# A change to a kernel

A Trainium2 kernel in Tile. Each change is traced through the code before it is run; then its result is given, and at the end why.

## The reference

~~~python
import numpy as np
def setup_inputs():
    batch, seq, hidden, n_experts, expert_hidden = 16, 512, 512, 8, 2048
    return {
        "x": np.random.randn(batch, seq, hidden).astype(np.float32),
        "router_logits": np.random.randn(batch, seq, n_experts).astype(np.float32),
        "expert_weights": np.random.randn(n_experts, hidden, expert_hidden).astype(np.float32),
    }
def reference(x: np.ndarray, router_logits: np.ndarray,
              expert_weights: np.ndarray) -> np.ndarray:
    logits_max = np.max(router_logits, axis=-1, keepdims=True)
    probs = np.exp(router_logits - logits_max)
    probs = probs / np.sum(probs, axis=-1, keepdims=True)
    batch, seq, hidden = x.shape
    n_experts = expert_weights.shape[0]
    expert_hidden = expert_weights.shape[2]
    output = np.zeros((batch, seq, expert_hidden), dtype=np.float32)
    for e in range(n_experts):
        expert_out = np.matmul(x, expert_weights[e])
        output += probs[:, :, e:e+1] * expert_out
    return output.astype(np.float32)
import numpy as _np_drawn
_drawn = setup_inputs
def setup_inputs():
    _np_drawn.random.seed(117245765)
    return _drawn()
~~~

## The kernel

This version passes the check below.

~~~python
from collections import deque
from contextlib import ExitStack, contextmanager
import concourse.bass as bass
import concourse.tile as tile
from concourse import bass_utils, mybir
from concourse.bass import ds, ts
from concourse._compat import with_exitstack
@with_exitstack
def kernel_body(
    ctx: ExitStack,
    tc: tile.TileContext,
    x: bass.AP,
    router_logits: bass.AP,
    expert_weights: bass.AP,
    out: bass.AP,
):
    nc = tc.nc
    P = 128
    f16 = mybir.dt.float16
    f32 = mybir.dt.float32
    ADD, SUB, MUL = mybir.AluOpType.add, mybir.AluOpType.subtract, mybir.AluOpType.mult
    AX = mybir.AxisListType.X
    B, S, H = x.shape
    E, _, EH = expert_weights.shape
    T = B * S
    C = H // P
    HE = E // 2
    NB = 512
    NH = EH // 2
    WARM = 10
    HQ = 256
    NHQ = T // HQ
    NI = NHQ // 2
    assert E == 8 and C == 4 and NH == 2 * NB
    x_f = x.flatten_outer_dims()
    out_f = out.flatten_outer_dims()
    dram = ctx.enter_context(tc.tile_pool(name="dram", bufs=1, space=bass.MemoryType.DRAM))
    wpool = ctx.enter_context(tc.tile_pool(name="wpool", bufs=15))
    zpool = ctx.enter_context(tc.tile_pool(name="zpool", bufs=8))
    spool = ctx.enter_context(tc.tile_pool(name="spool", bufs=3))
    xpool = ctx.enter_context(tc.tile_pool(name="xpool", bufs=10))
    hpool = ctx.enter_context(tc.tile_pool(name="hpool", bufs=12))
    cpool = ctx.enter_context(tc.tile_pool(name="cpool", bufs=1))
    K8 = 2 * C
    BLOCKS = ((0, 0), (1, 0), (0, 1), (1, 1))
    def h_tile(shape, dtype):
        return hpool.tile(shape, dtype, name="h", tag="h")
    def half():
        return h_tile([P, NB], f32)
    tiny = cpool.tile([P, 1], f32, name="tiny")
    nc.vector.memset(tiny, 0.0)
    nc.scalar.activation(out=tiny, in_=tiny, func=mybir.ActivationFunctionType.Exp)
    with tc.tile_pool(name="psum0", bufs=1, space=bass.MemoryType.PSUM) as psum0:
        zero = h_tile([P, NB], f16)
        nc.vector.memset(zero, 0.0)
        every = psum0.tile([P, 8, NB], f32, name="every")
        for i in range(WARM):
            nc.tensor.matmul(every[:, i % 8, :], zero[:, 0:P], zero, start=True, stop=True)
    psum = ctx.enter_context(tc.tile_pool(name="psum", bufs=6, space=bass.MemoryType.PSUM))
    last = {}
    ordered = [False]
    def note(i):
        last[i.ins.engine] = i.ins
        if ordered[0]:
            tc.keep_in_program_order(i)
    def dve(i):
        last[i.ins.engine] = i.ins
        tc.keep_in_program_order(i)
    act = dve
    def tt(o, a, b, op):
        dve(nc.vector.tensor_tensor(out=o, in0=a, in1=b, op=op))
    @contextmanager
    def behind():
        with ExitStack() as stack:
            for i in list(last.values()):
                stack.enter_context(tc.issue_after(i))
            yield
    def sp(o, i):
        note(nc.sync.dma_start(out=o, in_=i))
    def pool(o, i, **how):
        note(nc.gpsimd.dma_start(out=o, in_=i, **how))
    def bank():
        return psum.tile([P, NB], f32, name="ps", tag="ps")
    def bank2():
        return psum.tile([P, NB], f32, name="pt", tag="pt", bufs=2)
    def mm(ps, z, w, start, stop):
        note(nc.tensor.matmul(ps, z, w, start=start, stop=stop, skip_group_check=True))
    stored = {}
    def new_w():
        return wpool.tile([P, K8, NB], f16, name="w", tag="w")
    def new_u():
        return zpool.tile([P, K8, HQ], f16, name="u", tag="u", bufs=1)
    def new_z():
        return zpool.tile([P, K8, HQ], f16, name="z", tag="z")
    def cast_w(q, kn, e, t, parts=1):
        k, n = kn
        for c in range(0, C, C // parts):
            pool(t[:, ds(c, C // parts), :],
                 expert_weights[(q // 10 - 1) * HE + 2 * k + e, ds(c * P, C * P // parts),
                                ds((q % 10 - 1) * NH + n * NB, NB)].rearrange("(c p) n -> p c n", p=P))
    def cast_block(q, kn, t=None, parts=1):
        t = new_w() if t is None else t
        for e in range(2):
            cast_w(q, kn, e, t[:, ds(e * C, C), :], parts if e == 0 else 1)
        return t
    def kept_w(what, kn):
        if (what, kn) not in stored:
            stored[what, kn] = dram.tile([P, K8, NB], f16, name="wd")
        return stored[what, kn]
    def fetch_w(what, kn):
        t = new_w()
        note(nc.scalar.dma_start(out=t, in_=stored[what, kn]))
        return t
    def inner_sums(b, t7=None):
        w = {1: b[0, 0], 2: b[1, 0], 3: b[1, 1], 7: t7 or b[0, 1]}
        def step(p, x, y):
            if p not in w:
                w[p] = new_w()
            tt(w[p], x, y, SUB)
        return w, {5: lambda: step(5, b[0, 1], b[0, 0]), 6: lambda: step(6, b[1, 1], w[5]),
                   4: lambda: step(4, b[1, 0], w[6]), 7: lambda: step(7, b[1, 1], b[0, 1])}
    def third_sums(w):
        t = new_w().rearrange("p (s c) (h n) -> p s c h n", s=2, h=2)
        t = {5: t[:, 0, :, 0], 6: t[:, 0, :, 1], 7: t[:, 1, :, 0], 4: t[:, 1, :, 1]}
        b = w.rearrange("p (k c) (h n) -> p k c h n", k=2, h=2)
        tt(t[5], b[:, 0, :, 1], b[:, 0, :, 0], SUB)
        tt(t[6], b[:, 1, :, 1], t[5], SUB)
        tt(t[7], b[:, 1, :, 1], b[:, 0, :, 1], SUB)
        tt(t[4], b[:, 1, :, 0], t[6], SUB)
        return {**t, 1: b[:, 0, :, 0], 2: b[:, 1, :, 0], 3: b[:, 1, :, 1]}
    def softmax(lg, J, pf):
        mx = h_tile([P, J], f32)
        dve(nc.vector.tensor_reduce(out=mx, in_=lg, axis=AX, op=mybir.AluOpType.max))
        tt(lg, lg, mx.unsqueeze(2).to_broadcast([P, J, E]), SUB)
        nc.scalar.activation(out=lg, in_=lg, func=mybir.ActivationFunctionType.Exp)
        sm = h_tile([P, J], f32)
        dve(nc.vector.tensor_reduce(out=sm, in_=lg, axis=AX, op=ADD))
        dve(nc.vector.reciprocal(out=sm, in_=sm))
        n = pf.shape[1]
        tt(pf, lg.rearrange("p j e -> p e j")[:, 0:n], sm.unsqueeze(1).to_broadcast([P, n, J]), MUL)
        return pf
    lg_f = router_logits.flatten_outer_dims()
    P1, P2, PQ = 0, HE, 2 * HE
    xs0 = new_w()
    ROWS = ("(p j) h -> p j h", "(j p) h -> p j h")
    def cast_x(j):
        pool(xs0[:, ds(j, 2), :], x_f[ds(j * HQ, HQ), :].rearrange(ROWS[j // 4], p=P))
    def load_lg0(t):
        rows = lg_f.rearrange("(q h) e -> q h e", h=2 * HQ)[ds(2 * t, 2), 0:HQ]
        tile_ = lg0[t].rearrange("p (q j) e -> p q j e", j=2)
        if t == 0:
            sp(tile_, rows.rearrange("q (p j) e -> p q j e", p=P))
        else:
            for q in range(2):
                sp(tile_[:, q], rows[q].rearrange("(j p) e -> p j e", p=P))
    lg0 = [cpool.tile([P, 4, E], f32, name=f"lg0_{t}") for t in range(2)]
    load_lg0(0)
    cast_x(0)
    cast_x(2)
    ident = cpool.tile([P, P], f16, name="ident")
    nc.vector.memset(ident, 1.0)
    nc.gpsimd.affine_select(out=ident, in_=ident, compare_op=mybir.AluOpType.is_equal, fill=0.0, base=0,
                            pattern=[[-1, P]], channel_multiplier=1)
    b11 = {kn: new_w() for kn in BLOCKS}
    with behind():
        for kn in BLOCKS[:3]:
            cast_block(11, kn, b11[kn], 2 if kn == (0, 0) else 1)
    cast_x(4)
    cast_x(6)
    cast_block(11, BLOCKS[3], b11[BLOCKS[3]])
    def early_p(t):
        if t == 0:
            return softmax(lg0[t], 4, cpool.tile([P, HE, 4], f16, name="ph0"))
        pf = softmax(lg0[t], 4, cpool.tile([P, HE, 4], f32, name="pf0"))
        odd = pf.rearrange("p e (q j) -> p e q j", j=2)[:, :, :, 1]
        tt(odd[:, 0:2], odd[:, 0:2], odd[:, 2:4], ADD)
        ph = cpool.tile([P, HE, 4], f16, name="ph1")
        dve(nc.vector.tensor_copy(ph, pf))
        return ph
    def diag(p):
        d = h_tile([P, 4, P], f16)
        tt(d, ident.unsqueeze(1).to_broadcast([P, 4, P]), p.to_broadcast([P, 4, P]), MUL)
        return d
    def evacuate(o, ps, i):
        if i % 2:
            act(nc.scalar.copy(o, ps))
        else:
            dve(nc.vector.tensor_copy(o, ps))
    z0 = [zpool.tile([P, HE, C, P], f16, name="z", tag="z") for j in range(4)]
    ph0 = [early_p(0)]
    def diag_e(e):
        return diag(ph0[0][:, e].unsqueeze(2))
    def early_z0(e, d):
        for j in range(4):
            ps = bank()
            for c in range(C):
                mm(ps[:, ds(c * P, P)], xs0[:, j, ds(c * P, P)], d[:, j], c == 0, c == C - 1)
            evacuate(z0[j][:, e], ps.rearrange("p (c t) -> p c t", c=C), j)
    ones = cpool.tile([P, P], f16, name="ones")
    nc.vector.memset(ones, 1.0)
    xp1 = [[xpool.tile([P, C, HQ], f16, name=name, tag="x") for name in ("xT", "pT")] for t in range(2)]
    def diag_j(j):
        return diag(ph0[1][:, :, ds(j % 4, 1)])
    def early_xp1(j, d):
        t, rows = j // 2 - 2, ds(j % 2 * P, P)
        ps = (bank, bank2)[j % 2]()
        for c in range(C):
            mm(ps[:, ds(c * P, P)], xs0[:, j, ds(c * P, P)], ident, c == 0, c == C - 1)
        evacuate(xp1[t][0][:, :, rows], ps.rearrange("p (c t) -> p c t", c=C), 0)
        ps = (bank, bank2)[j % 2]()
        mm(ps, ones, d.rearrange("p e t -> p (e t)"), True, True)
        evacuate(xp1[t][1][:, :, rows], ps.rearrange("p (e t) -> p e t", e=HE), 1)
    R = 4
    J = HQ // R
    p_dram = dram.tile([NHQ, 3 * HE, HQ], f16, name="p_dram")
    lg_v = lg_f.rearrange("(h r j) e -> r h j e", r=R, j=J)
    lg_all = h_tile([P, J, E], f32)
    def load_logits():
        dve(nc.vector.memset(lg_all[:, 0, 0:1], 0.0))
        dve(nc.vector.memset(lg0[1][:, 0, 0:1], 0.0))
        load_lg0(1)
        for r in range(R):
            sp(lg_all[ds(r * NHQ, NHQ)], lg_v[r])
    def softmax_of_all():
        pf = softmax(lg_all, J, h_tile([P, E, J], f32))
        pq = h_tile([P, HE, J], f32)
        tt(pq, pf[:, 0:HE], pf[:, HE:E], ADD)
        low = ds(P // 2, P // 2)
        pv = pf.rearrange("p (s e) j -> p s e j", s=2)[low]
        tt(pv[:, :, 0:2], pv[:, :, 0:2], pv[:, :, 2:4], ADD)
        tt(pq[low, 0:2], pq[low, 0:2], pq[low, 2:4], ADD)
        ph = h_tile([P, 3 * HE, J], f16)
        act(nc.scalar.copy(ph[:, 0:E], pf))
        act(nc.scalar.copy(ph[:, E:], pq))
        for r in range(R):
            sp(p_dram[:, :, ds(r * J, J)], ph[ds(r * NHQ, NHQ)])
    kept = [dram.tile([2, HQ, NB], f32, name=f"kept_{i}") for i in range(NI)]
    ds_ = [diag_e(0), diag_e(1)]
    early_z0(0, ds_[0])
    ds_.append(diag_e(2))
    load_logits()
    early_z0(1, ds_[1])
    for n in range(2):
        ps = [bank2() if n == 0 and j < 2 else bank() for j in range(4)]
        for e in range(HE):
            if n == 0 and e < 2:
                early_z0(e + 2, ds_[e + 2])
                if e == 0:
                    ds_.append(diag_e(3))
            if n == 0 and e == 2:
                ph0.append(early_p(1))
                ds_ = [diag_j(j) for j in range(4, 8)]
                softmax_of_all()
                w, sums = inner_sums(b11, new_w())
                third = {1: third_sums(w[1])}
            for c in range(C):
                for j in range(4):
                    mm(ps[j], z0[j][:, e, c], b11[e // 2, n][:, e % 2 * C + c, :],
                       e + c == 0, e == HE - 1 and c == C - 1)
            if n == 1:
                for j in ((4, 5), (6, 7), (), ())[e]:
                    early_xp1(j, ds_[j - 4])
                if e == 0:
                    sums[5]()
                elif e == 1:
                    third[5] = third_sums(w[5])
        for j in range(4):
            o = half()
            act(nc.scalar.copy(o, ps[j]))
            sp(kept[j // 2][n].rearrange("(p j) m -> j p m", j=2)[j % 2], o)
    ordered[0] = True
    SLOT = 1.73
    STEPS = (1, 5, 6, 2, 7, 3, 4)
    HP = HQ // 2
    LAG = 0.3
    queue = deque()
    clock = {"pe": 0.0, "dve": 0.0}
    class Task:
        def __init__(self, cost, make):
            self.cost, self.make, self.done = cost, make, False
        def run(self):
            self.done = True
            clock["dve"] += self.cost
            self.make()
    def flush(task):
        while task is not None and not task.done:
            queue.popleft().run()
    def need(task):
        if task is not None and not task.done:
            flush(task)
            clock["pe"] = max(clock["pe"], clock["dve"])
    def later(cost, make, first=False):
        t = Task(cost, make)
        (queue.appendleft if first else queue.append)(t)
        return t
    def slack(slot=SLOT, lag=LAG):
        clock["dve"] = max(clock["dve"], clock["pe"])
        clock["pe"] += slot
        while queue and clock["dve"] < clock["pe"] - lag:
            queue.popleft().run()
    def evacuated(cost=0.69):
        clock["dve"] = max(clock["dve"], clock["pe"]) + cost
    x_dram = {}
    class XBlock:
        by_hook = False
        def __init__(self, h, tile_=None):
            self.h, self.t, self.xs, self.new = h, tile_, None, tile_ is not None
        def begin(self):
            if self.t is None and self.h in x_dram:
                self.t = xpool.tile([P, C, HQ], f16, name="xT", tag="x")
                sp(self.t, x_dram[self.h])
            elif self.t is None:
                self.xs = xpool.tile([P, HQ // P, H], f16, name="xs", tag="x")
                pool(self.xs, x_f[ds(self.h * HQ, HQ), :].rearrange("(j p) h -> p j h", p=P))
        def finish(self):
            if self.xs is not None:
                self.t = xpool.tile([P, C, HQ], f16, name="xT", tag="x")
                for j in range(HQ // P):
                    note(nc.sync.dma_start_transpose(out=self.t[:, :, ds(j * P, P)], in_=self.xs[:, j, :]))
                self.xs, self.new = None, True
        def store(self):
            if self.new:
                x_dram[self.h] = dram.tile([P, C, HQ], f16, name=f"x_{self.h}")
                sp(x_dram[self.h], self.t)
                self.new = False
    class PBlock:
        by_hook = False
        def __init__(self, h, first, tile_=None):
            self.h, self.first, self.t = h, first, tile_
        def begin(self):
            if self.t is None:
                self.t = xpool.tile([P, HE, HQ], f16, name="pT", tag="x")
                sp(self.t, p_dram[self.h, ds(self.first, HE), :].partition_broadcast(P))
        def finish(self):
            pass
        store = finish
    def times(z, k, xb, pb):
        tt(z.rearrange("p (e c) t -> p e c t", e=2), xb.t.unsqueeze(1).to_broadcast([P, 2, C, HQ]),
           pb.t[:, ds(2 * k, 2)].unsqueeze(2).to_broadcast([P, 2, C, HQ]), MUL)
    class Left:
        def __init__(self, xb, pb, less=None, of=None, kept=None):
            self.xb, self.pb, self.less, self.of, self.kept = xb, pb, less, of, kept
            self.t, self.task, self.s2, self.i = [None, None], {}, None, None
        def make(self, k):
            if self.of is not None:
                need(self.of.task[k])
            t = self.t[k] = new_z()
            times(t, k, self.xb, self.pb)
            if self.less is not None:
                u = new_u()
                times(u, k, *self.less)
                tt(t, t, u, SUB)
            if self.of is not None:
                tt(t, self.of.t[k], t, SUB)
            if self.kept is not None:
                tt(t, t, self.kept.t[:, ds(k * K8, K8), :], SUB)
        def queue_make(self, k):
            cost = 1.22 + (2.45 if self.less is not None else 0) + (0 if self.of is None and self.kept is None else 1.23)
            self.task[k] = later(cost, lambda: self.make(k))
        def queue_s2(self):
            def make():
                self.s2 = spool.tile([P, K8, HP], f16, name="d", tag="d")
                tt(self.s2, self.t[0][:, :, ds(HP, HP)], self.t[0][:, :, ds(0, HP)], SUB)
            self.task["s2"] = later(0.69, make)
        def queue_i(self):
            def make():
                self.i = new_z()
                two = "p k (h t) -> p h k t"
                tt(self.i.rearrange(two, h=2), self.t[1].rearrange(two, h=2),
                   self.s2.unsqueeze(1).to_broadcast([P, 2, K8, HP]), SUB)
            self.task["i"] = later(1.22, make)
        def op(self, p):
            need(self.task[{1: 0, 5: 0, 6: "s2", 2: 1, 4: 1, 3: "i", 7: "i"}[p]])
            if p == 6:
                return self.s2
            t, i = {1: (self.t[0], 0), 5: (self.t[0], 1), 2: (self.t[1], 0), 4: (self.t[1], 1),
                    3: (self.i, 0), 7: (self.i, 1)}[p]
            return t[:, :, ds(i * HP, HP)]
    z_dram = {}
    class ZBlock:
        by_hook = False
        def __init__(self, q):
            self.q, self.t = q, None
        def begin(self):
            self.t = new_w().rearrange("p k (two t) -> p (k two) t", two=2)
            sp(self.t, z_dram[self.q])
        def finish(self):
            pass
        store = finish
    class Thirds:
        def __init__(self, a, b, weights, room=None):
            self.a, self.b, self.weights, self.room = a, b, weights, room
            self.s, self.task = {}, None
        def make(self, p):
            e0, e1 = ds(0, C), ds(C, C)
            a, b = self.a.t[0], self.b.t[0]
            if self.room is not None and p == 5:
                t = self.room().rearrange("p (s c) (two t) -> p s c two t", s=2, two=2)
                self.places = {p: t[:, i // 2, :, i % 2] for i, p in enumerate((5, 6, 3, 7))}
            x, y, op = {5: (b[:, e0], b[:, e1], ADD), 6: (5, a[:, e0], SUB),
                        3: (a[:, e1], 6, SUB), 7: (a[:, e0], b[:, e0], SUB)}[p]
            o = h_tile([P, C, HQ], f16) if self.room is None else self.places[p]
            tt(o, *(self.s[v] if isinstance(v, int) else v for v in (x, y)), op)
            self.s[p] = o
        def queue(self):
            self.a.queue_make(0)
            self.b.queue_make(0)
            for p in (5, 6, 3, 7):
                self.task = later(0.69, lambda p=p: self.make(p))
            for left in (self.a, self.b):
                left.queue_s2()
            for left in (self.a, self.b):
                left.queue_make(1)
        def op(self, p, part):
            need(self.task)
            a, b = self.a.t[0], self.b.t[0]
            z = {1: a[:, 0:C], 2: a[:, C:K8], 4: b[:, C:K8]}.get(p)
            return (self.s[p] if z is None else z)[:, :, ds(part * HP, HP)]
    class Right:
        def __init__(self, w=None, tasks=None):
            self.w, self.task = w, tasks or {}
        def build(self, b):
            self.w, sums = inner_sums(b)
            return sums
        def queue_sum(self, sums, p, first=False):
            def make():
                flush(self.task.get({6: 5, 7: 5, 4: 6}.get(p)))
                sums[p]()
            self.task[p] = later(2.29, make, first)
        def op(self, p):
            need(self.task.get(p))
            return self.w[p]
    class Twos:
        def __init__(self, a, b, weights):
            self.a, self.b, self.weights, self.s, self.task = a, b, weights, {}, None
        def make(self):
            e0, e1 = ds(0, C), ds(C, C)
            a, b = (left.t[1][:, :, ds(0, HP)] for left in (self.a, self.b))
            t = new_z().rearrange("p (s c) (two t) -> p s c two t", s=2, two=2)
            for i, (p, x, y, op) in enumerate(((5, b[:, e0], b[:, e1], ADD), (6, 5, a[:, e0], SUB),
                                               (3, a[:, e1], 6, SUB), (7, a[:, e0], b[:, e0], SUB))):
                self.s[p] = t[:, i // 2, :, i % 2]
                tt(self.s[p], *(self.s[v] if isinstance(v, int) else v for v in (x, y)), op)
        def queue(self):
            self.task = later(1.68, self.make)
        def op(self, r):
            need(self.task)
            if r in self.s:
                return self.s[r]
            left = self.b if r == 4 else self.a
            return left.op(2)[:, ds(0 if r == 1 else C, C), :]
    TN = {2: (0, 0), 3: (0, 1), 4: (1, 0), 7: (1, 1)}
    class Product:
        def __init__(self, right, left, sink, base=None, steps=STEPS):
            self.right, self.left, self.sink, self.base, self.steps = right, left, sink, base, steps
            self.loads, self.banks, self.o = [], {}, {}
            self.apart = self.two = False
        def step(self, p):
            b = "q" if p in (5, 3) else "b" if p == 2 else "x"
            if p in (1, 5):
                self.banks[b] = (bank if p == 1 else bank2)()
            z, w = self.left.op(p), self.right.op(p)
            for k in range(K8):
                mm(self.banks[b], z[:, k, :], w[:, k, :], p in (1, 5) and k == 0, k == K8 - 1)
        def post(self, p):
            x, q, b = (self.banks.get(n) for n in "xqb")
            if self.base is not None:
                self.post_on_base(p, x, q, b)
            else:
                self.post_alone(p, x, q, b)
            if p in TN:
                self.sink(TN[p], self.o[TN[p]])
        def post_alone(self, p, x, q, b):
            o = self.o
            if p == 1 and self.two:
                o[0, 0] = half()
                act(nc.scalar.copy(o[0, 0], x))
            elif p == 1:
                self.banks["b"] = bank()
                act(nc.scalar.copy(self.banks["b"], x))
            elif p in (5, 6):
                tn = (1, 1) if p == 5 else (0, 1)
                o[tn] = half()
                act(nc.scalar.copy(o[tn], q if p == 5 else x))
            elif p in (2, 4):
                if TN[p] not in o:
                    o[TN[p]] = half()
                act(nc.scalar.copy(o[TN[p]], b if p == 2 else x))
            else:
                evacuated()
                tt(o[TN[p]], x if p == 7 else q, o[TN[p]], ADD)
        def post_on_base(self, p, x, q, b):
            o = self.o
            tn = {1: (0, 0), 5: (1, 1), 6: (0, 1)}.get(p) or TN[p]
            first = tn not in o
            base = self.base(tn) if first else o[tn]
            if first:
                o[tn] = half() if self.apart else base
            if p == 2:
                act(nc.scalar.copy(o[tn], b))
                return
            evacuated()
            if p == 1:
                self.banks["b"] = bank()
                tt(self.banks["b"], x, base, ADD)
            else:
                tt(o[tn], q if p in (5, 3) else x, base, ADD)
    KEPT_Z = 14
    ND = 7
    ON_BASE = 14
    def out_rows(q, odd, cols, tn):
        t, n = tn
        return out_f[ds((2 * q + odd) * HQ + t * HP, HP), ds(cols * NH + n * NB, NB)]
    def to_out(q, odd, cols, **how):
        return lambda tn, o: pool(out_rows(q, odd, cols, tn), o, **how)
    class Base:
        def __init__(self, source):
            self.source, self.t = source, {}
        def fetch(self, tn):
            self.t[tn] = half()
            sp(self.t[tn], self.source(tn))
        def __call__(self, tn):
            return self.t[tn]
    INNER = ((0, 0), (1, 1), (0, 1), (1, 0))
    stages = []
    hooks, late, wait_for = {}, {}, {}
    def at(stage, slot, make):
        hooks.setdefault((stage, slot), []).append(make)
    def add(*products):
        stages.append(products)
        return len(stages) - 1
    right = {r: Right() for r in (2, 5, 6, 7, 4, 3)}
    right[1] = Right(w, {p: Task(2.29, sums[p]) for p in (6, 7, 4)})
    lefts, xs, ps_, bases = {}, {}, {}, {}
    def xblock(h):
        if h not in xs:
            xs[h] = XBlock(h)
        return xs[h]
    def left_of(r, q, fresh=True):
        a, b = 2 * q, 2 * q + 1
        if r == 1:
            pt = PBlock(a, P1, xp1[q - 2][1] if q in (2, 3) else None)
            if q in (2, 3):
                xs[a] = XBlock(a, xp1[q - 2][0])
            return Left(xblock(a), pt), [xblock(a), pt]
        if r in (2, 4):
            h, pt = (a, PBlock(a, P2)) if r == 2 else (b, PBlock(b, P2))
            return Left(xblock(h), pt), [xblock(h), pt]
        if r == 5:
            pt = PBlock(b, PQ)
            return Left(xblock(b), pt), [xblock(b), pt]
        if r == 6:
            pt = PBlock(a, P1)
            return Left(xblock(a), pt, of=lefts[5, q]), [xblock(a), pt]
        if r == 3 and q < KEPT_Z:
            pt, kept_z = PBlock(a, P2), ZBlock(q)
            return Left(xblock(a), pt, kept=kept_z), [xblock(a), pt, kept_z]
        pa, pb = PBlock(a, P1 if r == 7 else PQ), PBlock(b, P1 if r == 7 else PQ)
        return Left(xblock(a), pa, (xblock(b), pb)), [xblock(a), pa, xblock(b), pb]
    def kept_rows(q):
        return lambda tn: kept[q][tn[1], ds(tn[0] * HP, HP), :]
    def product(r, q, **how):
        left, loads = left_of(r, q)
        lefts[r, q] = left
        p = None
        if r == 1:
            def sink(tn, o):
                pool(kept_rows(q)(tn), o)
            p = Product(right[1], left, sink)
        elif r == 2:
            if q >= ON_BASE:
                bases[2, q] = Base(kept_rows(q))
            p = Product(right[2], left, to_out(q, 0, 0), bases.get((2, q)))
        elif r == 5:
            bases[6, q] = m1 = Base(kept_rows(q))
            m1.task = {}
            p = Product(right[5], left, to_out(q, 1, 0))
        elif r == 6:
            m1 = bases[6, q]
            def base(tn):
                need(m1.task[tn])
                return m1.t[tn]
            p = Product(right[6], left, to_out(q, 0, 1), base)
        elif r == 7:
            base = bases[7, q] = Base(lambda tn: out_rows(q, 0, 1, tn))
            p = Product(right[7], left, to_out(q, 1, 1), base)
        elif r == 4:
            p = Product(right[4], left, to_out(q, 1, 0, accum_op=ADD), products[7, q].o.__getitem__)
        else:
            p = Product(right[3], left, to_out(q, 0, 1, accum_op=ADD), **how)
        p.loads = loads
        products[r, q] = p
        return p
    products = {}
    def start_loads(stage):
        if stage < len(stages):
            for p in stages[stage]:
                for load in p.loads:
                    if not load.by_hook:
                        load.begin()
    def finish_loads(stage):
        if stage < len(stages):
            for p in stages[stage]:
                for load in p.loads:
                    load.finish()
    def store_loads(stage):
        if stage < len(stages):
            for p in stages[stage]:
                for load in p.loads:
                    load.store()
    def queue_left(left):
        if not left.task:
            left.queue_make(0)
            left.queue_s2()
            left.queue_make(1)
    thirds = {}
    def by_thirds(stage):
        some = stages[stage]
        left = thirds[stage]
        cols = [ds(i * HQ, HQ) for i in range(2)]
        place, keep = {}, {}
        def at_once(what):
            if what not in place:
                t = place[what] = (bank2 if what[0] == "x" else bank)()
                if what[0] in "gh":
                    some["gh".index(what[0])].banks["x" if what[1] == 1 else "q"] = t
            return place[what]
        slot = 0
        for n, (p, r) in enumerate(((1, 1), (5, 1), (1, 5), (1, 6), (5, 6), (5, 5), (1, 2),
                                    (1, 7), (5, 7), (1, 3), (1, 4), (5, 2), (5, 3), (5, 4))):
            if n in (0, 4, 7, 11):
                for make in hooks.get((stage, slot), ()):
                    make()
                slot += 1
                if slot == 2:
                    queue_lefts(stage + 1)
                    start_loads(stage + 2)
            x = at_once(("x", p))[:, cols[0]]
            q = at_once("q")[:, cols[p // 5]] if n > 1 else None
            g = at_once(("g", p))
            if r == 1:
                if left.room is None and p == 1:
                    kept_ = zpool.tile([P, 2, NB], f32, name="z", tag="z")
                    keep = {1: kept_[:, 0], 5: kept_[:, 1]}
                elif left.room is not None:
                    keep[p] = half()
            o = q if r in (5, 3) else g[:, cols[0]] if r == 2 else x
            z, w = left.op(r, p // 5), left.weights[p][r]
            for c in range(C):
                mm(o, z[:, c, :], w[:, c, :], (r == 1 or (p, r) == (1, 5)) and c == 0, c == C - 1)
            slack(0.4375, LAG if n < 6 else 1.3)
            if r == 1:
                act(nc.scalar.copy(g[:, cols[0]], x))
            elif r == 5:
                act(nc.scalar.copy(keep[p][:, cols[1]], q))
            elif r == 6:
                act(nc.scalar.copy(keep[p][:, cols[0]], x))
            elif r == 7:
                evacuated(0.42)
                tt(at_once(("h", p))[:, cols[1]], x, keep[p][:, cols[1]], ADD)
            elif r == 3:
                evacuated(0.42)
                tt(g[:, cols[1]], q, keep[p][:, cols[0]], ADD)
                if p == 1:
                    some[0].post(1)
            elif r == 4:
                act(nc.scalar.copy(place["h", p][:, cols[0]], x))
                if p == 1:
                    some[1].post(1)
        for product in some:
            product.post(5)
        return 4
    twos = {}
    def by_twos(stage):
        some, of = stages[stage], twos[stage]
        c0, c1 = (ds(i * HQ, HQ) for i in range(2))
        x, q, g, h = bank2(), bank2(), bank(), bank()
        keep = []
        def small(r):
            o = q if r in (5, 3) else g if r == 2 else x
            o = o[:, c1 if o is q else c0]
            z, w = of.op(r), of.weights[2][r]
            for c in range(C):
                mm(o, z[:, c, :], w[:, c, :], r in (1, 5) and c == 0, c == C - 1)
            slack(0.4375, 1.3)
            if r == 1:
                act(nc.scalar.copy(g[:, c0], x[:, c0]))
            elif r == 5:
                keep.append(half())
                act(nc.scalar.copy(keep[0][:, c1], q[:, c1]))
            elif r == 6:
                act(nc.scalar.copy(keep[0][:, c0], x[:, c0]))
            elif r == 7:
                evacuated(0.42)
                tt(h[:, c1], x[:, c0], keep[0][:, c1], ADD)
            elif r == 3:
                evacuated(0.42)
                tt(g[:, c1], q[:, c1], keep[0][:, c0], ADD)
                end(0, g)
            elif r == 4:
                act(nc.scalar.copy(h[:, c0], x[:, c0]))
                end(1, h)
        def end(i, of):
            o = some[i].o[0, 0]
            evacuated()
            tt(o, of, o, ADD)
            some[i].sink((0, 0), o)
        def full(i, p):
            some[i].step(p)
            slack()
            some[i].post(p)
        for slot, todo in enumerate((((1,), (5,)), ((0, 6),), ((6,), (2,)), ((1, 6), (7,), (3,)), ((0, 7),), ((4,), (1, 7))), 4):
            for make in hooks.get((stage, slot), ()):
                make()
            for what in todo:
                (small if len(what) == 1 else full)(*what)
            if slot + 1 == 5:
                store_loads(stage + 1)
            if slot + 1 == 7:
                finish_loads(stage + 2)
        return 10
    def queue_lefts(stage):
        if stage in thirds:
            if thirds[stage].task is None:
                thirds[stage].queue()
        elif stage < len(stages):
            for p in stages[stage]:
                queue_left(p.left)
    def run(stage):
        some = stages[stage]
        if stage in twos:
            twos[stage].queue()
        for p in some:
            p.left.queue_i()
        n = by_thirds(stage) if stage in thirds else 0
        if stage in twos:
            n = by_twos(stage)
        for i in range(n // 2, len(some[0].steps)):
            for p in some:
                for make in hooks.get((stage, n), ()):
                    make()
                p.step(p.steps[i])
                slack()
                p.post(p.steps[i])
                n += 1
                if n == wait_for.get(stage, 1):
                    queue_lefts(stage + 1)
                if n == late.get(stage, 1):
                    start_loads(stage + 2)
                if n == 5:
                    store_loads(stage + 1)
                if n == 7:
                    finish_loads(stage + 2)
    def fetch_at(stage, slot, base, *tns):
        for tn in tns:
            at(stage, slot, lambda tn=tn: base.fetch(tn))
    for q in range(2, 16, 2):
        add(product(1, q), product(1, q + 1))
    xs.clear()
    for q in (2, 4, 0, 6, 8, 10, 12, 14):
        add(product(2, q), product(2, q + 1))
    for q in range(ON_BASE, 16):
        k = len(stages) - 1
        for slot, tn in zip((8, 10, 12, 13), INNER):
            fetch_at(k if tn == (1, 0) else k - 1, 3 if tn == (1, 0) else slot, bases[2, q], tn)
    xs.clear()
    k5 = add(product(5, 0), product(5, 1))
    add(product(6, 0))
    for q in range(1, 15):
        add(product(6, q), product(5, q + 1))
    some = product(6, 15)
    xs.clear()
    k7 = add(some, product(7, 0))
    for q in range(15):
        add(product(4, q), product(7, q + 1))
    some = product(4, 15)
    xs.clear()
    k3 = add(some, product(3, KEPT_Z))
    for q in range(0, KEPT_Z, 2):
        add(product(3, q), product(3, q + 1))
    end = add(product(3, 15))
    late[k3 - 1] = 6
    late[k3] = 10
    late[k7] = 12
    products[4, 15].apart = True
    def claim(of, tn):
        of[tn] = half()
    at(k7 - 1, 7, lambda: claim(products[5, 15].o, (1, 0)))
    def joined(q, tn):
        m1 = bases[6, q]
        m1.task[tn] = later(0.69, lambda: tt(m1.t[tn], m1.t[tn], products[5, q].o[tn], SUB), True)
    for q in range(16):
        k = k5 + 1 + q
        duo = len(stages[k - 1]) == 2
        for slot, tn in zip((2, 4, 6, 8) if duo else (1, 2, 3, 4), INNER):
            fetch_at(k - 1, slot, bases[6, q], tn)
        for tn, where in zip(INNER, ((k - 1, 12), (k - 1, 13), (k - 1, 13), (k, 3)) if duo
                             else ((k - 1, 5), (k - 1, 6), (k - 1, 6), (k, 3))):
            at(*where, lambda q=q, tn=tn: joined(q, tn))
        for slot, tn in zip((7, 9, 11, 17) if q else (10, 12, 14, 17), INNER):
            fetch_at(k7 + q - 1 + slot // 14, slot % 14, bases[7, q], tn)
    def wedge(kn, e):
        t = new_w()
        a, b = t[:, ds(0, C), :], t[:, ds(C, C), :]
        rows = ds(e * C, C)
        own = b11[kn][:, rows, :]
        def casts():
            cast_w(12, kn, e, a)
            cast_w(22, kn, e, b)
        def send(what, u):
            pool(kept_w(what, kn)[:, rows, :], u)
        def t3():
            u = new_u().rearrange("p (c two) t -> p c (two t)", two=2)
            tt(u, b, a, SUB)
            send("t3", u)
        def in_place():
            tt(own, own, a, SUB)
        def t2():
            send("b22", b)
            tt(a, b, own, ADD)
            send("t2", a)
        return casts, [t3, in_place, t2]
    def wedge_at(stage, slot, kn, e, then):
        made = []
        def begin():
            casts, made_ = wedge(kn, e)
            casts()
            made.extend(made_)
        def go_on():
            for make in made:
                later(1.22, make)
        at(stage, slot, begin)
        at(*then, go_on)
    b21, t2 = {}, {}
    def cast21(kn):
        b21[kn] = cast_block(21, kn)
    for kn, where in zip(((0, 0), (0, 1), (1, 1), (1, 0)), ((1, 8), (3, 2), (5, 0), (5, 9))):
        at(*where, lambda kn=kn: cast21(kn))
    def sums_at(stage, slot, r, of, ps, first=False):
        def go():
            if right[r].w is None:
                right[r].sums = right[r].build(of)
            for p in ps:
                right[r].queue_sum(right[r].sums, p, first)
        at(stage, slot, go)
    sums_at(ND - 1, 5, 2, b21, (5,))
    sums_at(ND - 1, 7, 2, b21, (6,))
    sums_at(ND - 1, 9, 2, b21, (7,))
    sums_at(ND - 1, 12, 2, b21, (4,))
    ODD = 0, 1
    for i, (kn, e) in enumerate((kn, e) for kn in (ODD, (0, 0), (1, 1), (1, 0)) for e in range(2)):
        stage = ND + i - 2 if kn != ODD else 2 + 2 * i
        wedge_at(stage, 2, kn, e, (stage + 1, 0))
    def fetch_at_w(stage, slot, of, what, kn):
        at(stage, slot, lambda: of.__setitem__(kn, fetch_w(what, kn)))
    ORDER = ((0, 0), (0, 1), (1, 1), (1, 0))
    made = {}
    def cast_odd(q):
        made[q] = cast_block(q, ODD)
    def odd_t4():
        def make():
            tt(made[21], made[21], t2[ODD], SUB)
            pool(kept_w("t4", ODD), made.pop(21))
        later(2.29, make)
    def sums_in_place(part, b, r, cost):
        def one(p, o, x, y):
            def make():
                tt(o, x, y, SUB)
                part(p, o)
            return later(cost, make)
        one(5, b[0, 0], b[0, 1], b[0, 0])
        one(7, b[0, 1], b[1, 1], b[0, 1])
        one(6, b[1, 1], b[1, 1], b[0, 0])
        return one(4, b[1, 0], b[1, 0], b[1, 1])
    last2 = k5 - 1
    at(last2, 8, lambda: cast_odd(21))
    for i, kn in enumerate(ORDER):
        fetch_at_w(last2, 2 + 2 * i, t2, "t2", kn)
    for stage, slot, p in ((last2 - 2, 8, 5), (last2 - 1, 6, 6), (last2 - 1, 10, 7), (last2, 1, 4)):
        sums_at(stage, slot, 5, b11, (p,))
    sums_at(last2, 9, 6, t2, (5, 6))
    at(k5, 4, odd_t4)
    sums_at(k5, 5, 6, t2, (7, 4))
    at(k5, 9, lambda: queue_left(stages[k5 + 2][0].left))
    def slots_after(stage, slot, n):
        slot += n
        while slot >= 7 * len(stages[stage]):
            slot -= 7 * len(stages[stage])
            stage += 1
        return stage, slot
    def part_of(what, kn, chunks):
        return kept_w(what, kn)[:, chunks, :]
    last_part = [None]
    def by_parts(stage, slot, every, r, load, between, when):
        for j in range(4):
            b, chunks = {}, ds(2 * j, 2)
            def begin(b=b, j=j, chunks=chunks):
                flush(last_part[0])
                t = new_w()
                for i, kn in enumerate(ORDER):
                    b[kn] = t[:, ds(2 * i, 2), :]
                    load(b[kn], kn, j, chunks)
            def go_on(b=b, chunks=chunks):
                for kn in b:
                    if kn != ODD:
                        between(b[kn], kn, chunks)
            def end(b=b, chunks=chunks):
                last_part[0] = sums_in_place(lambda p, o: pool(part_of((r, p), (0, 0), chunks), o), b, r, 0.69)
            at(*slots_after(stage, slot, j * every), begin)
            if between is not None:
                at(*slots_after(stage, slot, j * every + when[0]), go_on)
            at(*slots_after(stage, slot, j * every + when[-1]), end)
    def cast_part(q):
        def load(t, kn, j, chunks):
            k, n = kn
            pool(t, expert_weights[(q // 10 - 1) * HE + 2 * k + j // 2, ds(j % 2 * 2 * P, 2 * P),
                                   ds((q % 10 - 1) * NH + n * NB, NB)].rearrange("(c p) n -> p c n", p=P))
        return load
    def load_part(what):
        def load(t, kn, j, chunks):
            pool(t, part_of(what, kn, chunks))
        return load
    def load_p4(t, kn, j, chunks):
        (load_part("t4") if kn == ODD else cast_part(21))(t, kn, j, chunks)
    def less_t2(t, kn, chunks):
        def make():
            tt(t, t, t2[kn][:, chunks, :], SUB)
            pool(part_of("t4", kn, chunks), t)
        later(0.69, make)
    by_parts(k5 + 2, 4, 38, 4, load_p4, less_t2, (9, 20))
    by_parts(k7 + 4, 4, 36, 3, load_part("b22"), None, (9,))
    RAW = {1: (0, 0), 2: (1, 0), 3: (1, 1)}
    def turnover(stage, place, r, raw, every=3):
        right[r].w = {}
        def fetch(p):
            if p in RAW:
                right[r].w[p] = fetch_w(raw, RAW[p])
            else:
                right[r].w[p] = fetch_w((r, p), (0, 0))
        if every == 3:
            at(stage - 1, 9, lambda: fetch(1))
        for i, p in enumerate(STEPS[every == 3:]):
            at(*slots_after(stage, place + 1, every * i), lambda p=p: fetch(p))
    t3, ahead = {}, {}
    def begin_ahead():
        ahead[5] = fetch_w("t3", ODD)
    def ahead_part(e):
        ahead[e] = new_u().rearrange("p (c two) t -> p c (two t)", two=2)
        note(nc.scalar.dma_start(out=ahead[e], in_=part_of("t3", (0, 0), ds(e * C, C))))
    def ahead_sum(e):
        o = ahead[5][:, ds(e * C, C), :]
        right[7].task[5] = later(1.22, lambda: tt(o, o, ahead[e], SUB))
    at(k7 - 3, 1, begin_ahead)
    for e, load, go in ((0, (k7 - 3, 2), (k7 - 3, 9)), (1, (k7 - 3, 13), (k7 - 2, 6))):
        at(*load, lambda e=e: ahead_part(e))
        at(*go, lambda e=e: ahead_sum(e))
    for slot, kn in zip((2, 4, 6, 8), ((0, 0), (1, 1), (1, 0), ODD)):
        fetch_at_w(k7 - 1, slot, t3, "t3", kn)
    def build_7():
        right[7].sums = right[7].build(t3)
        right[7].w[5] = ahead[5]
    at(k7 - 1, 9, build_7)
    for stage, slot, p in ((k7 - 1, 11, 6), (k7, 2, 7), (k7, 3, 4)):
        sums_at(stage, slot, 7, t3, (p,), p == 6)
    turnover(k7, 0, 4, "t4")
    turnover(k3 - 1, 1, 3, "b22", 2)
    for q in range(KEPT_Z):
        z_dram[q] = dram.tile([P, 2 * K8, HQ], f16, name=f"z_{q}")
        def keep_z(k, q=q):
            sp(z_dram[q][:, ds(k * K8, K8), :], lefts[6, q].t[k])
        k, half_way = k5 + 1 + q, 7 * len(stages[k5 + q]) * 9 // 14
        at(k - 1, half_way, lambda keep_z=keep_z: keep_z(0))
        at(k, 5, lambda keep_z=keep_z: keep_z(1))
    def load_z(q):
        load = products[3, q].loads[-1]
        load.by_hook = True
        return load.begin
    at(k3 - 1, 10, load_z(0))
    at(k3, 2, load_z(1))
    third2, third3 = {}, {}
    def third_at(stage, slot, of, r, p):
        def make():
            of[p] = third_sums(right[r].w[p])
        at(stage, slot, lambda: later(2.76, make))
    third_at(1, 5, third, 1, 2)
    for stage in range(2, ND - 1):
        twos[stage] = Twos(*(p.left for p in stages[stage]), third)
        for p in stages[stage]:
            p.two = True
    third_at(ND, 5, third2, 2, 1)
    third_at(ND, 7, third2, 2, 5)
    third_at(k3, 3, third3, 3, 1)
    third_at(k3, 5, third3, 3, 5)
    wait_for[k3] = 6
    wait_for[k7] = 4
    def add_kept(q, n, t):
        pool(out_f[ds(2 * q * HQ + t * HP, HP), ds(n * NB, NB)], kept[q][n, ds(t * HP, HP), :], accum_op=ADD)
    for first, stage, every in ((0, k7 + 3, 15), (12, k3 + 5, 14)):
        for n, q in enumerate(range(first, min(first + 12, ON_BASE))):
            for i in range(4):
                at(*slots_after(stage, 0, every * n + every * i // 4), lambda q=q, i=i: add_kept(q, i // 2, i % 2))
    finish = products[3, 15]
    finish.base = Base(lambda tn: out_rows(15, 0, 1, tn))
    finish.sink = lambda tn, o: sp(out_rows(15, 0, 1, tn), o)
    for slot, tn in zip((6, 8, 10, 12), INNER):
        fetch_at(end - 1, slot, finish.base, tn)
    finish.steps = (1, 5, 6, 3, 7, "2a", 4, "2b")
    cols = {"2a": ds(0, NB // 2), "2b": ds(NB // 2, NB // 2)}
    ends = {}
    def step_at_end(p, step=finish.step):
        if p not in cols:
            return step(p)
        z, w, c = finish.left.op(2), finish.right.op(2), cols[p]
        for k in range(K8):
            mm(ends[p][:, c], z[:, k, :], w[:, k, c], False, k == K8 - 1)
    def post_at_end(p, post=finish.post):
        o = finish.base((0, 0))
        if p == 1:
            for half_, c in cols.items():
                ends[half_] = bank()
                tt(ends[half_][:, c], finish.banks["x"][:, c], o[:, c], ADD)
        elif p in cols:
            c = cols[p]
            rows = out_rows(15, 0, 1, (0, 0))[:, c]
            if p == "2a":
                dve(nc.vector.tensor_copy(o[:, c], ends[p][:, c]))
                sp(rows, o[:, c])
            else:
                act(nc.scalar.copy(o[:, c], ends[p][:, c]))
                note(nc.scalar.dma_start(out=rows, in_=o[:, c]))
        else:
            post(p)
    finish.step, finish.post = step_at_end, post_at_end
    for stage in range(1, ND):
        thirds[stage] = Thirds(*(p.left for p in stages[stage]), third)
    for stage in range(ND + 1, last2):
        thirds[stage] = Thirds(*(p.left for p in stages[stage]), third2)
    for stage in range(k3 + 1, end):
        thirds[stage] = Thirds(*(p.left for p in stages[stage]), third3, new_w)
    need_first = [right[1].task[p] for p in (6, 7, 4)]
    for p in (2, 3):
        lefts[1, p].queue_make(0)
    queue.append(need_first[0])
    for p in (2, 3):
        lefts[1, p].queue_s2()
    for p in (2, 3):
        lefts[1, p].queue_make(1)
    queue.extend(need_first[1:])
    start_loads(1)
    store_loads(0)
    finish_loads(1)
    for k in range(len(stages)):
        run(k)
_INS = ['x', 'router_logits', 'expert_weights']
_OUTS = [((16, 512, 2048), 'float32')]
def kernel(**inputs):
    import numpy as _np
    import concourse.bacc as _bacc
    import concourse.tile as _tile
    from concourse import mybir as _mybir
    from concourse.bass_utils import run_bass_kernel_spmd as _run
    nc = _bacc.Bacc("TRN2", target_bir_lowering=False, num_devices=1)
    arrays, args = {}, []
    for name in _INS:
        a = _np.ascontiguousarray(inputs[name])
        if a.dtype.kind in "iu":
            a = a.astype(_np.int64)
        arrays[f"in_{name}_dram"] = a
        args.append(nc.dram_tensor(f"in_{name}_dram", a.shape, _mybir.dt.from_np(a.dtype), kind="ExternalInput").ap())
    for i, (shape, dtype) in enumerate(_OUTS):
        dt = _mybir.dt.from_np(_np.dtype(dtype))
        args.append(nc.dram_tensor(f"out_{i}_dram", shape, dt, kind="ExternalOutput").ap())
    with _tile.TileContext(nc) as tc:
        kernel_body(tc, *args)
    r = _run(nc, [arrays], core_ids=[0])
    got = tuple(r.results[0][f"out_{i}_dram"] for i in range(len(_OUTS)))
    return got[0]
~~~

## The check

Each version is built for the chip and then run in the instruction-level simulator with its race detector on. The run must end, and the outputs must be finite and agree with the reference within bounds. A version can fail by a data race, a semaphore race, a deadlock, NaN or inf, wrong values, a read of memory that it has not written, or a refusal by the build. The simulator fills memory that was never written with NaN and refuses most reads of bytes that still belong to an earlier tile. Tile gives a tile its slot at its first write; tiles of one tag take their slots in the order in which the code first writes them, while other ready work may be reordered; a deadlock over slots is found when the kernel is built.

## Change 1, to the kernel above

~~~diff
--- before.py
+++ after.py
@@ -508,6 +508,7 @@
     KEPT_Z = 14
     ND = 7
     ON_BASE = 14
+    WITH_KEPT = (5, 1, 7, 9, 11)
     def out_rows(q, odd, cols, tn):
         t, n = tn
         return out_f[ds((2 * q + odd) * HQ + t * HP, HP), ds(cols * NH + n * NB, NB)]
@@ -568,7 +569,7 @@
                 pool(kept_rows(q)(tn), o)
             p = Product(right[1], left, sink)
         elif r == 2:
-            if q >= ON_BASE:
+            if q >= ON_BASE or q in WITH_KEPT:
                 bases[2, q] = Base(kept_rows(q))
             p = Product(right[2], left, to_out(q, 0, 0), bases.get((2, q)))
         elif r == 5:
@@ -709,7 +710,7 @@
             some[i].step(p)
             slack()
             some[i].post(p)
-        for slot, todo in enumerate((((1,), (5,)), ((0, 6),), ((6,), (2,)), ((1, 6), (7,), (3,)), ((0, 7),), ((4,), (1, 7))), 4):
+        for slot, todo in enumerate((((1,), (0, 6)), ((5,), (6,)), ((1, 6),), ((2,), (7,), (3,)), ((0, 7),), ((4,), (1, 7))), 4):
             for make in hooks.get((stage, slot), ()):
                 make()
             for what in todo:
@@ -759,8 +760,8 @@
     xs.clear()
     for q in (2, 4, 0, 6, 8, 10, 12, 14):
         add(product(2, q), product(2, q + 1))
-    for q in range(ON_BASE, 16):
-        k = len(stages) - 1
+    for q in (*WITH_KEPT, *range(ON_BASE, 16)):
+        k = next(i for i, some in enumerate(stages) if products.get((2, q)) in some)
         for slot, tn in zip((8, 10, 12, 13), INNER):
             fetch_at(k if tn == (1, 0) else k - 1, 3 if tn == (1, 0) else slot, bases[2, q], tn)
     xs.clear()
@@ -995,10 +996,9 @@
     wait_for[k7] = 4
     def add_kept(q, n, t):
         pool(out_f[ds(2 * q * HQ + t * HP, HP), ds(n * NB, NB)], kept[q][n, ds(t * HP, HP), :], accum_op=ADD)
-    for first, stage, every in ((0, k7 + 3, 15), (12, k3 + 5, 14)):
-        for n, q in enumerate(range(first, min(first + 12, ON_BASE))):
-            for i in range(4):
-                at(*slots_after(stage, 0, every * n + every * i // 4), lambda q=q, i=i: add_kept(q, i // 2, i % 2))
+    for n, q in enumerate(q for q in range(ON_BASE) if q not in WITH_KEPT):
+        for i in range(4):
+            at(*slots_after(k7 + 3, 0, 20 * n + 5 * i), lambda q=q, i=i: add_kept(q, i // 2, i % 2))
     finish = products[3, 15]
     finish.base = Base(lambda tn: out_rows(15, 0, 1, tn))
     finish.sink = lambda tn, o: sp(out_rows(15, 0, 1, tn), o)
~~~

### Trace

1. The diff, in order.
- Hunk 1 adds `WITH_KEPT = (5, 1, 7, 9, 11)`.
- Hunk 2 gives products `(2, q)` for these q a `Base(kept_rows(q))`. They now go through `post_on_base` and hold "h" tiles from the fetch on.
- Hunk 3 reorders `by_twos`: PSUM tiles x, q, g, h and the `keep` tile.
- Hunk 4 places the base fetches by searching `stages` for the product.
- Hunk 5 replaces the `add_kept` schedule: nine q, starting at `k7 + 3`, with step 20.

2. Hunk 3, order of the partial products. The new order is small 1, full(0,6); small 5, small 6; full(1,6); small 2, 7, 3; full(0,7); small 4, full(1,7). Does small 6 find `keep[0]`? Small 5 appends it just before. Is x right? The sum grows in the order 1, 6, 7, 4, and each value is evacuated in between, as required. Small 3 needs g with r=2 in it, and small 2 comes earlier in the same slot. Both products finish steps 6 and 7 before `return 10`, which resumes at steps 3 and 4. Live "h" tiles: two each of o00, o11 and o01, one keep and up to four thirds make 11 of 12, the same peak as before. PSUM "ps" use is four product banks plus g and h, which is 6. This hunk is sound.

3. Hunk 4, stages. Stages 0-6 hold r=1. Stage 7 holds (2,3), 8 holds (4,5), 9 holds (0,1), 10 holds (6,7), 11 holds (8,9), 12 holds (10,11), 13 holds (12,13) and 14 holds (14,15). For q=5, k=8: fetches run at stage 7 slots 8, 10, 12 and at stage 8 slot 3. Stage 8 is by thirds, where slot 3 runs at n=11, and the (1,0) base is first read by `post(4)`. The (0,0) base, fetched at slot 8 of stage 7, precedes its read in `post(1)`. For q=11, k=12, the slots of stage 11 exist as well. For 14 and 15, k stays 14.

4. Hunk 2, values. `kept[1]` is written in the head part in natural row order ("(p j) m -> j p m" matches the cast of x). `kept[q]` for the others comes from the r=1 sink. `kept_rows(q)(tn)` and `add_kept` address the same rows and columns, so M1 is added once either way, and `add_kept` skips these q.

5. Hunk 5, hooks. Nine q remain: 0, 2, 3, 4, 6, 8, 10, 12, 13. The last offset is 20*8 + 15 = 175 slots after `k7 + 3`. Since k3 = k7 + 16, there are 13*14 = 182 slots before k3, so every hook fires. The target columns belong to the first half of out, while r=3 writes the second half. No overlap with r=3.

6. "h" tiles with bases, middle stage. At n=6: p0 holds o11, o01 and o00, p1 holds four base tiles, and the next thirds hold up to four. That makes 11 of 12. At n=8 the o00 tiles are sunk, so 5 + 4 + 1 = 10. It fits.

7. PSUM "ps" tag (`bufs=6`) in `by_thirds` at stage 8. `at_once` uses `bank2` only for "x"; "q", "g" and "h" use `bank()`.
- n=0: g1. n=1: g5. n=2: q. n=7: h1. n=8: h5. That is five.
- n=9, (1,3): `some[0].post(1)` makes b0, the sixth.
- n=10, (1,4): `some[1].post(1)` makes b1, the seventh.

8. Which of the six can be released for b1? g1 is `some[0].banks["x"]`, which step 6 needs. g5 is `some[0].banks["q"]`, read by `post(5)` and step 3. h1 and h5 are the same for `some[1]`. b0 is needed by step 2. Only q can go, and its last uses are at n=12, (5,3): matmuls into `cols[1]` of q, then `tt(g[:, cols[1]], q, keep[p][:, cols[0]], ADD)` on VectorE. So b1's first write must wait for that VectorE add.

9. Why does the version before the change survive seven tiles? There b1 is written by `act(nc.scalar.copy(self.banks["b"], x))`. ScalarE waits, while TensorE runs n=11 (g5 columns, no evacuation) and n=12 (q), and VectorE runs the add at n=12. None of these needs a ScalarE instruction after the waiting copy: ScalarE's next one belongs to n=13. Then q is released and the copy goes ahead.

10. With the change, `some[1]` in stage 8 is (2,5), which has a base. `post_on_base(1)` does `self.banks["b"] = bank()` and `tt(self.banks["b"], x, base, ADD)`. `tt` goes through `dve`, hence `tc.keep_in_program_order(i)`, on VectorE. The add that releases q is also a `tt`, and it is issued later, at n=12. So b1's write waits for q's release, q's release waits for the n=12 add, and that add stands behind b1's write in the kept VectorE order. The Trainium skill also states that VectorE's queue is strict FIFO.

11. Might reordering break the cycle? Both instructions are pinned by `keep_in_program_order`, so the add cannot go first. Could b0 and b1 swap? No, b0 comes first and is held until step 2. Could an x bank serve? That is tag "pt", a separate pair. Stage 14 has bases on both products but is not in `thirds` (`range(ND + 1, last2)` ends at 13). There the banks are x and b for each product, with q in "pt", so four of "ps". This is why the old `ON_BASE` use never met the cycle.

12. The other chosen q (1, 7, 9, 11) are all second products of thirds stages and repeat the pattern; stage 8 meets it first. It depends on no timing: seven tiles of one tag against six slots, with the seventh's writer ahead of the releasing reader on one ordered engine. Values, hooks and "h" space close without a fault. The forecast is a slot deadlock, found when the kernel is built.

Verdict before the run: it deadlocks (chance of passing: 5 in 100).

### Result

The version deadlocked.

~~~text
DeadlockException: Deadlock detected!
Tile ps_2550 (needed by I-2551, InstTensorTensor from kernel.py::71) is waiting for a slot of tag 'ps' (without tag= or offset=, a tile's tag is its name) of pool 'psum' (bufs=6); all of that tag's slots are held by ps_2472, ps_2482, ps_2488, ps_2530, ps_2536, ps_2543.
If the tiles on a line above must be live at the same time, raise bufs= for their tag or give some of them another tag.
  line 1073, in kernel: with _tile.TileContext(nc) as tc:
~~~

## Trying a fix

Steps 7 to 10 found this. The message's waiting ps_2550, first written by InstTensorTensor I-2551, fits b1; the six listed holders fill bufs=6. The repair must put b1's VectorE write behind the (5, 3) add that frees q, for products with a base only.

~~~diff
--- before.py
+++ after.py
@@ -665,7 +665,9 @@
                 if p == 1:
                     some[0].post(1)
+                elif some[1].base is not None:
+                    some[1].post(1)
             elif r == 4:
                 act(nc.scalar.copy(place["h", p][:, cols[0]], x))
-                if p == 1:
+                if p == 1 and some[1].base is None:
                     some[1].post(1)
         for product in some:
~~~

The add that releases q now precedes b1's write on VectorE, and h1, which that write reads, is complete since (1, 4). Step 2 comes later, and q's matmuls leave written-bits set on all 512 columns. Products without a base keep their order. What remains is the "h" tag, where bases, outputs and the next thirds reach about 11 of 12, and stages that the deadlock kept from being built; both look sound. Chance of passing: 85 in 100.

The patched version passed the check.

The run confirms that the slot cycle is gone and that bases, "h" tiles and the later stages fit with the fetches placed as the change had them; no hunk was tested alone, and the patched version was not run on a chip. The patch cures the fault. It gives up only the early base add of the second product, now after (5, 3), and takes back no part of the change.

## Why change 1 failed

The deciding rule is in the code: "ps" has six slots, and `dve` calls `tc.keep_in_program_order(i)`, so the writer of a seventh tile must not stand in front of the instruction that frees a slot on the same engine. Before the change that writer was a ScalarE copy, which could wait while VectorE went on to the releasing add.

On a chip. The build stops while the instructions are being ordered, so no program exists and nothing reaches a chip.

The trace in hindsight. The forecast was right. Steps 7 to 10 decided it. The recount gives the same seven tiles, the nine remaining q, the last offset 175 and the 182 slots. The result fits `(2, 5)` being the first product whose seventh tile is written on VectorE; earlier seventh tiles, as in stage 1, are written on ScalarE. The failing build did not get far enough to test the "h" count of step 6. The patched version keeps the same fetch slots and passes, so the "h" tiles close without a deadlock there, although the run does not show the exact count.

To carry over. When a change moves the first write of a pool tile from one engine to another, count the live tiles of its tag at that point. If the tag is full, check that no instruction on which the release of a slot depends is kept behind that write on the new engine.
